# Two-layer decoder step: differential attention with paged cache, then gated linear attention

A Trainium2 kernel in raw Bass, and a series of changes to it. Each change is traced through the code, then its result is given.

The kernel runs an even layer with differential attention, over the prompt and over a paged key/value cache for the sample rows, and then an odd layer with gated linear attention. Five engine programs run side by side and are ordered by hand-placed semaphores; `barrier` drains all five between phases. Projections split operands into high and low parts and add three matmul products per tile in `ps`. The odd layer works through NT prompt chunks and one sample chunk: the Scalar engine forms decay exponentials in `ee`, the Pool engine forms `qb`, `ks` and `e_last`, the Tensor engine forms pair products, and the Vector engine merges them into `aT` by masked copies. `attT` is reused there for `mt`, the sample states, `v_m` and `y_o`, which are the same bytes as `v_m`.

## The kernel

This version passes the check below. Parts that the changes do not touch are left out, as marked.

~~~python
import math
from contextlib import ExitStack
import concourse.bass as bass
from concourse import mybir
F32 = mybir.dt.float32
F32R = mybir.dt.float32r
BF16 = mybir.dt.bfloat16
I32 = mybir.dt.int32
ACT = mybir.ActivationFunctionType
ALU = mybir.AluOpType
AX = mybir.AxisListType.X
ds = bass.ds
P = 128
EPS = 1e-5
NEG = -1e30
class Chain:
    def __init__(self, eng, sem):
        self.eng, self.sem, self.base, self.k = eng, sem, 0, 0
    def link(self, ins):
        ins.then_inc(self.sem, 1)
        self.k += 1
        self.eng.wait_ge(self.sem, self.base + self.k)
    def enter(self, i, per):
        self.start = self.base + self.k
        self.base, self.k, self.per = i * per + self.start, 0, per
    def leave(self, trips):
        assert self.k == self.per, (self.k, self.per)
        self.base, self.k = self.start + trips * self.per, 0
def build_step(nc, a, o, scr):
    D = a["norm_w"].shape[1]
    SEQ = a["x_prompt"].shape[1]
    DB, DS = a["x_sample"].shape[:2]
    NS = DB * DS
    TOK = SEQ + NS
    NT = SEQ // P
    KT = D // P
    PAGES = a["page_table"].shape[1]
    NPHYS, PAGE = a["cache_k"].shape[1:3]
    H = a["cache_k"].shape[3]
    DH = a["cache_k"].shape[4] // 2
    HW = H * 2 * DH
    DV = a["state_gla"].shape[4]
    GH = a["state_gla"].shape[2]
    CW = a["conv_w"].shape[2]
    CH = 256
    NCH0 = a["w_in_even"].shape[2] // CH
    NCH1 = (a["w_in_odd"].shape[2] - 16) // CH
    ODD = a["w_in_odd"].shape[2]
    SC = DH ** -0.5
    LAM0 = 0.8 - 0.6 * math.exp(0.0)
    QK_SC = float(P) ** -0.5
    HALVES = [64, 32, 16, 8, 4, 2, 1]
    assert P == PAGE and NS == 64 and HW == 512 and D == 1024 and GH == H == 4
    TS = [(0, 512), (512, 1024), (1024, TOK)]
# ... lines 55 to 58 left out
    with top:
        def sem(n):
            return top.enter_context(nc.semaphore(n))
        def sb(n, shape, dt=F32, where=top):
            return where.enter_context(nc.sbuf_tensor(n, shape, dt))
# ... lines 64 to 140 left out
        la = sb("la", [P, GH * P], F32, gl)
        ee = sb("ee", [P, 2, GH, P], F32, gl)
        e_last = sb("e_last", [P, GH, DB], F32, gl)
        qb = sb("qb", [P, GH, P], F32, gl)
        ks = sb("ks", [P, GH, P], F32, gl)
        kst = sb("kst", [P, GH * P], F32, gl)
# ... lines 147 to 152 left out
        sg = sb("sg", [P, 2 * GH, P], F32, gl)
        mh = sb("mh", [P, 2 * GH, P], F32R, gl)
        ml = sb("ml", [P, 2 * GH, P], F32R, gl)
        gl.close()
        free = attT[:, :, :].rearrange("p h t -> p (h t)")
        s0_b = free[:, 0:2 * GH * DV].rearrange("p (s h v) -> p s h v", s=2, h=GH)
        wo_raw = free[:, 0:2 * KT * P].rearrange("p (s k n) -> p s k n", s=2, k=KT)
        v_m = free[:, 2 * GH * DV:3 * GH * DV]
        y_o = v_m
        mt = free[:, 3 * GH * DV:4 * GH * DV].rearrange("p (m t) -> p m t", t=P)
        ps = top.enter_context(nc.psum_tensor("ps", [P, 8, 512], F32))
        phase_end = sem("phase_end")
        passed_pe, passed_dve, passed_pool = sem("passed_pe"), sem("passed_dve"), sem("passed_pool")
        x_in = [sem("x_in0"), sem("x_in1")]
        norm_in = sem("norm_in")
        vec_in = sem("vec_in")
        vecT_ready = sem("vecT_ready")
        lam_ready = sem("lam_ready")
        lam_exp = sem("lam_exp")
        act_step = sem("act_step")
        dve_step = sem("dve_step")
        pool_step = sem("pool_step")
        block = top.enter_context(nc.Block())
        def rd(t):
            return t.bitcast(F32)
        def wait_apart(eng, passed, *waits):
            for q, n in waits:
                eng.wait_ge(q, n)
            eng.sem_inc(passed, 1)
        class Norm:
            def __init__(self, l):
                self.rstd = sem(f"n{l}_rstd")
                self.xs_ready = sem(f"n{l}_xs_ready")
                self.T_ready = sem(f"n{l}_T_ready")
                self.hi = sem(f"n{l}_hi")
                self.lo = sem(f"n{l}_lo")
        class Proj:
            def __init__(self, l):
                self.raw_in = [sem(f"p{l}_raw_in{s}") for s in range(2)]
                self.hi = sem(f"p{l}_hi")
                self.lo = sem(f"p{l}_lo")
                self.acc_ready = sem(f"p{l}_acc_ready")
                self.acc_used = sem(f"p{l}_acc_used")
                self.stored = [sem(f"p{l}_stored{s}") for s in range(2)]
        norms = [Norm(0), Norm(1)]
        projs = [Proj(0), Proj(1)]
        po = Proj(2)
        def barrier(eng, n):
            eng.drain().then_inc(phase_end, 1)
            eng.wait_ge(phase_end, 5 * (n + 1))
        def cols(m):
            return ds(m * P, P)
        att_in = [sem(f"att_in{s}") for s in range(2)]
        kv_T = sem("kv_T")
# ... lines 207 to 314 left out
        def acc(m):
            return ps[:, 3 * m:3 * m + 3, :].rearrange("p a b -> p (a b)")
        @block.sync
        def _(sp):
# ... lines 319 to 328 left out
            def stream(p, view, n):
                for s in range(2):
                    sp.dma_start(wraw[:, s], view[:, :, s * CH:(s + 1) * CH]).then_inc(p.raw_in[s], 16)
                with sp.Fori(1, n // 2) as j:
                    for s in range(2):
                        sp.wait_ge(p.lo, 2 * j + s - 1)
                        sp.dma_start(wraw[:, s], view[:, :, ds((2 * j + s) * CH, CH)]).then_inc(p.raw_in[s], 16)
            stream(projs[0], w0_v, NCH0)
            barrier(sp, 0)
            def head_loads(h, s):
                for dst, first in ((q_in, 0), (k_in, 2 * H * DH)):
                    for half in range(2):
                        sp.dma_start(dst[half * DH:(half + 1) * DH, s, :],
                                     act0[ds(h * DH + first + half * H * DH, DH), :]).then_inc(att_in[s], 16)
                sp.dma_start(v_in[:, s, :], act0[ds(h * P + 4 * H * DH, P), :]).then_inc(att_in[s], 16)
# ... lines 344 to 350 left out
            def key_pages(b, first):
                for s in range(4):
                    if not first:
                        sp.wait_ge(kT_ready, (PAGES + 1) * b + 4 * s + 4 - (PAGES + 1))
                    for g in range(4):
                        page = sp.value_load(pages_sb[0:1, ds(b * PAGES + 4 * s + g, 1)], min_val=0, max_val=NPHYS - 1)
                        sp.dma_start(kring[:, s, g, :], ck[ds(page, 1), :, :].rearrange("a p d -> p (a d)")).then_inc(k_page[s], 16)
# ... lines 358 to 382 left out
            def chunk_loads(s, lo, t0, n):
                for dst, m in ((qk_c, 0), (v_c, 2 * GH), (g_c, 4 * GH)):
                    sp.dma_start(dst[:, s, :, lo:P], a1[m:m + 2 * GH, :, ds(t0, n)].rearrange("m p t -> p m t")).then_inc(g_in[s], 16)
                sp.dma_start(lr_c[0:16, s, lo:P], act1[25 * P - 16:25 * P, ds(t0, n)]).then_inc(g_in[s], 16)
            def y_store(c):
                sp.wait_ge(y_norm, c + 1)
                if isinstance(c, int) and c == NT:
                    sp.dma_start(ys_o, y_o[P - NS:P, :]).then_inc(y_out, 16)
                else:
                    sp.dma_start(yp_o[ds(c, 1), :, :].rearrange("a p d -> p (a d)"), y_o[:, :]).then_inc(y_out, 16)
            sp.dma_start(w_up[0:16, :], a["w_gate_up"][0]).then_inc(up_in, 16)
            sp.dma_start(w_up[16:17, :], a["b_gate"]).then_inc(up_in, 16)
# ... lines 395 to 407 left out
            sp.wait_ge(m_mixed, NT - 1)
            chunk_loads(0, P - NS, SEQ, NS)
            s0v = a["state_gla"][0].rearrange("b h k v -> b k h v")
            s0o = o["gla_sample"][0].rearrange("b h k v -> b k h v")
# ... lines 412 to 417 left out
                sp.dma_start(s0o[b], s0_b[:, b % 2]).then_inc(s0_out[b % 2], 16)
                if b + 2 < DB:
                    sp.wait_ge(s0_out[b % 2], 16 * (b // 2 + 1))
                    sp.dma_start(s0_b[:, b % 2], s0v[b + 2]).then_inc(s0_in[b % 2], 16)
            y_store(NT)
            sp.wait_ge(y_out, 16 * (NT + 1))
            for s in range(2):
                sp.wait_ge(s0_out[s], 16 * DB // 2)
            barrier(sp, 6)
        @block.gpsimd
        def _(pool):
            ch = Chain(pool, pool_step)
            def sel(view, pattern, base, mult, fill, op=ALU.is_ge):
                ch.link(pool.affine_select(out=view, in_=view, pattern=pattern, compare_op=op, fill=fill,
                                           base=base, channel_multiplier=mult))
            ch.link(pool.memset(x1[0:64, NT, :], 0.0))
            ch.link(pool.memset(eps_b[:, :], EPS))
            ch.link(pool.memset(ones[:, :], 1.0))
            ch.link(pool.memset(ident[:, :], 0.0))
            sel(ident[:, :], [[-1, P]], 0, 1, 1.0, ALU.not_equal)
            ch.link(pool.memset(identb[:, :], 0.0))
            sel(identb[:, :], [[-1, P]], 0, 1, 1.0, ALU.not_equal)
            ch.link(pool.memset(causal[:, :], 0.0))
            sel(causal[:, :], [[-1, P]], 0, 1, NEG)
            ch.link(pool.memset(new_mask[:, :], 0.0))
# ... lines 443 to 466 left out
            def low_parts(p, n):
                with pool.Fori(0, n // 2) as j:
                    for s in range(2):
                        pool.wait_ge(p.hi, 2 * j + s + 1)
                        pool.tensor_tensor(wl[:, s], wraw[:, s], rd(wh[:, s]), ALU.subtract).then_inc(p.lo, 1)
            low_parts(projs[0], NCH0)
            barrier(pool, 0)
            ch.link(pool.memset(q_pair[:, :, :, :], 0.0))
            pool.memset(smax[:, 0, :], 0.0).then_inc(qp_zero, 1)
            with pool.Fori(0, H) as h:
                pool.wait_ge(rows_ready, 6 * h + 6)
# ... lines 478 to 485 left out
            def value_pages(b, first):
                if not first:
                    pool.wait_ge(so_ready, b)
                pool.dma_start(k_new[:, :], ks_b[ds(b, 1), :, :].rearrange("a s d -> (a s) d")).then_inc(new_in, 16)
                pool.dma_start(v_new[:, :], vs_b[ds(b, 1), :, :].rearrange("a s d -> (a s) d")).then_inc(new_in, 16)
                for s in range(4):
                    if not first:
# ... lines 493 to 501 left out
            for j in range(4):
                pool.wait_ge(cv_in, 48 * (j + 1))
                if j:
                    pool.wait_ge(mixed, H + j)
                else:
                    pool.wait_ge(stT_rows, 1)
                ch.link(pool.tensor_copy(u_s[:, :, 0:2], st_T[:, j, :].rearrange("p (b r) -> p b r", r=2)))
# ... lines 509 to 520 left out
            low_parts(projs[1], NCH1)
            pool.wait_ge(projs[1].hi, NCH1 + 1)
            pool.tensor_tensor(wl[:, 0, :, 0:P], wraw[:, 0, :, 0:P], rd(wh[:, 0, :, 0:P]), ALU.subtract).then_inc(projs[1].lo, 1)
            barrier(pool, 5)
            pool.memset(lr_c[:, :, :], 1.0).then_inc(g_ones, 1)
            ch.link(pool.memset(st_g[:, :, :], 0.0))
            pool.memset(aT[:, :, :], 0.0).then_inc(g_zero, 1)
            for n in range(D // P):
                pool.wait_ge(wo_hi, n + 1)
                pool.tensor_tensor(wol[:, :, n * P:(n + 1) * P], wo_raw[:, n % 2],
                                   rd(woh[:, :, n * P:(n + 1) * P]), ALU.subtract).then_inc(wo_lo, 1)
            def chunk(c, s, t0, use):
                wait_apart(pool, passed_pool, (g_in[s], 64 * (use + 1)))
                pool.tensor_scalar(qk_c[:, s, 0:GH, :], qk_c[:, s, 0:GH, :], QK_SC, None, ALU.mult).then_inc(q_scaled, 1)
                wait_apart(pool, passed_pool, (ge_gla, c + 1))
                pool.tensor_scalar(sg[:, :, :], sg[:, :, :], 1.0, None, ALU.add).then_inc(sg_one, 1)
                wait_apart(pool, passed_pool, (e_exp, 9 * c + 1), (q_scaled, c + 1),
                           *([] if isinstance(c, int) and c == 0 else [(st_ready, GH * c)]))
                if isinstance(c, int) and c == NT:
                    ch.link(pool.tensor_copy(e_last[:, :, :], ee[:, 0, :, P - NS + DS - 1:P:DS]))
                else:
                    ch.link(pool.tensor_copy(e_last[:, :, 0:1], ee[:, 0, :, P - 1:P]))
                pool.tensor_tensor(qb[:, :, :], qk_c[:, s, 0:GH, :], ee[:, 0, :, :], ALU.mult).then_inc(qb_ready, 1)
                pool.wait_ge(e_exp, 9 * c + 2)
                pool.tensor_tensor(ks[:, :, :], qk_c[:, s, GH:2 * GH, :], ee[:, 1, :, :], ALU.mult).then_inc(ks_ready, 1)
                pool.wait_ge(sg_rec, c + 1)
                pool.tensor_tensor(sg[:, :, :], sg[:, :, :], g_c[:, s, :, :], ALU.mult).then_inc(sg_ready, 1)
            chunk(0, 0, 0, 0)
            with pool.Fori(0, NT // 2 - 1) as j:
                ch.enter(j, 2)
                chunk(2 * j + 1, 1, 0, j)
                chunk(2 * j + 2, 0, 0, j + 1)
            ch.leave(NT // 2 - 1)
            chunk(NT - 1, 1, 0, NT // 2 - 1)
            pool.wait_ge(st_ready, GH * NT)
            pool.dma_start(o["gla_prompt"][0, 0].rearrange("h k v -> k h v"), st_g[:, :, :]).then_inc(gp_out, 16)
            pool.wait_ge(oT_ready, NT)
            pool.memset(aT[:, :, :], 0.0).then_inc(g_zero, 1)
            chunk(NT, 0, P - NS, NT // 2)
            pool.wait_ge(gp_out, 16)
            barrier(pool, 6)
        @block.scalar
        def _(act):
            ch = Chain(act, act_step)
            def rsqrt(out, src, mean, sem_=None):
                ch.link(act.activation(out, src, ACT.Ln, bias=eps_b[:, :], scale=mean))
                ins = act.activation(out, out, ACT.Exp, scale=-0.5)
                ins.then_inc(sem_, 1)
            def norm_high(n):
                def high(t, slot, c0, n0):
                    for q in range(2):
                        act.wait_ge(n.T_ready, 2 * t + q + 1)
                        src = ps[:, 2 * slot + q, :].rearrange("p (k i) -> p k i", i=P)[:, :, P - n0:P]
                        act.activation(xh[:, 4 * q:4 * q + 4, ds(c0, n0)], src, ACT.Copy).then_inc(n.hi, 1)
# ... lines 575 to 578 left out
            def norm_stats(n):
                for t in range(NT + 1):
                    if n is norms[0] and t in (0, 4):
                        act.wait_ge(x_in[t // 4], 16 if t == 0 else 32)
                        if t == 4:
                            act.wait_ge(pool_step, 2)
                    ch.link(act.activation(xs[:, t % 2, :], x1[:, t, :], ACT.Square, accum_out=ssq[:, t:t + 1]))
                rsqrt(rstd[:, :], ssq[:, :], 1.0 / D, n.rstd)
            def high_parts(p, n, view, base, after=0):
                def hi(j, s):
                    act.wait_ge(p.raw_in[s], 16 * (j + 1))
                    if not (isinstance(j, int) and j == 0):
                        act.wait_ge(p.acc_ready, base * (2 * j + s - 1))
                    act.activation(wh[:, s], wraw[:, s], ACT.Copy).then_inc(p.hi, 1)
                def store(j, s):
                    if view is None:
                        return
                    for m in range(2):
                        u = 4 * j + 2 * s + m
                        act.wait_ge(p.acc_used, u + 1)
                        act.dma_start(view[ds(u, 1), :, :].rearrange("a p t -> p (a t)"), stage[:, m]).then_inc(p.stored[m], 16)
# ... lines 600 to 626 left out
                def group(n, dst, width, sem_):
                    act.wait_ge(kv_T, 18 * h + n + 1)
                    act.activation(dst, ps[:, 4 + n % 2, 0:width], ACT.Copy).then_inc(sem_, 1)
# ... lines 630 to 660 left out
            with act.Fori(0, DB) as b:
                for g in range(0, PAGES + 1, 2):
                    w = P if g < PAGES else DS
                    act.wait_ge(kT_ready, (PAGES + 1) * b + g + 1)
                    act.wait_ge(kp_ready, (PAGES + 1) * b + max(g - 2, 0))
                    act.activation(kT[:, g % 3, 0:H * w], ps[:, g % 3, 0:H * w], ACT.Copy).then_inc(kT_used[0], 1)
                act.wait_ge(ss_ready, b + 1)
                act.activation(p_new[:, :], p_new[:, :], ACT.Exp, scale=SC).then_inc(ps_exp, 1)
                act.activation(p_s[:, :, :], p_s[:, :, :], ACT.Exp, scale=SC).then_inc(ps_exp, 1)
# ... lines 670 to 693 left out
            for n in range(D // P):
                act.wait_ge(wo_in[n % 2], 16 * (n // 2 + 1))
                act.activation(woh[:, :, n * P:(n + 1) * P], wo_raw[:, n % 2], ACT.Copy).then_inc(wo_hi, 1)
            def front(c, s, use, levels):
                act.wait_ge(z_ready, c + 1)
                ch.link(act.activation(zt[:, :], ps[:, 0, :], ACT.Abs))
                ch.link(act.activation(zt[:, :], zt[:, :], ACT.Exp, scale=-1.0))
                act.activation(zt[:, :], zt[:, :], ACT.Ln, bias=1.0).then_inc(z_abs, 1)
                for n in range(2):
                    act.wait_ge(vT_ready, 2 * c + n + 1)
                    act.activation(v_tok[:, n * 512:(n + 1) * 512], ps[:, 2 + n, :], ACT.Copy).then_inc(v_ready, 1)
                act.wait_ge(g_in[s], 64 * (use + 1))
                if not (isinstance(c, int) and c == 0):
                    act.wait_ge(m_mixed, c)
                act.activation(sg[:, :, :], g_c[:, s, :, :], ACT.Exp, scale=-1.0).then_inc(ge_gla, 1)
                exps(c, 0, 2)
            def exps(c, l0, l1):
                for l in range(l0, l1):
# ... lines 712 to 714 left out
                    elif l >= 2:
                        act.wait_ge((qb_ready, ks_ready)[l - 2], c + 1)
                    else:
                        act.wait_ge(x_ready, 7 * c)
                    act.activation(ee[:, l % 2, :, :].rearrange("p h i -> p (h i)"), ps[:, (1 + l) % 2, :],
                                   ACT.Exp, scale=1.0 / 16).then_inc(e_exp, 1)
            def gated(c):
                act.wait_ge(m_mixed, c + 1)
                act.wait_ge(y_ready, 2 * c)
                act.activation(mh[:, :, :], mt[:, :, :], ACT.Copy).then_inc(mh_ready, 1)
            def final(c, t):
                act.wait_ge(y_used, 2 * c + 2)
                if not (isinstance(c, int) and c == 0):
                    act.wait_ge(y_norm, c)
                    act.wait_ge(y_out, 16 * c)
                ch.link(act.activation(y_o[:, :], x1[:, ds(t, 1), :].rearrange("p a d -> p (a d)"), ACT.Square, accum_out=ssq[:, 0:1]))
                rsqrt(rstd[:, 0:1], ssq[:, 0:1], 1.0 / D, y_rstd)
            def back(c):
                act.wait_ge(ksT_ready, c + 1)
                act.activation(kst[:, :], ps[:, 2, :], ACT.Copy).then_inc(kst_ready, 1)
                act.wait_ge(oT_ready, c + 1)
                for d in range(2):
                    act.activation(sq1[:, d, :, :].rearrange("p h i -> p (h i)"), ps[:, 6 + d, :], ACT.Square).then_inc(sq1_ready, 1)
            def r1(c):
                act.wait_ge(r_ready, c + 1)
                rsqrt(rs1[:, :], ps[:, 5, :], 1.0 / DV, rs1_ready)
            def body(c, s, use, L=9):
                r1(c - 1)
                front(c, s, use, L)
                gated(c - 1)
                exps(c, 2, 4)
                if L > 4:
                    exps(c, 4, 6 if L > 6 else L)
                final(c - 1, c - 1)
                if L > 6:
                    exps(c, 6, L)
                back(c)
# ... lines 752 to 756 left out
                body(2 * j + 1, 1, j)
                body(2 * j + 2, 0, j + 1)
            ch.leave(NT // 2 - 1)
            body(NT - 1, 1, NT // 2 - 1)
            body(NT, 0, NT // 2, 5)
            r1(NT)
            gated(NT)
            final(NT, NT)
            barrier(act, 6)
        @block.vector
        def _(v):
            ch = Chain(v, dve_step)
            def normalize(n, ready):
                def scale(t, s):
                    if not (isinstance(t, int) and t < 2):
                        v.wait_ge(n.T_ready, 2 * t - 2)
                    src = x1[:, ds(t, 1), :].rearrange("p a d -> p (a d)")
                    v.scalar_tensor_tensor(out=xs[:, s, :], in0=src, scalar=rstd_col(t), in1=norm_bc[:, :],
                                           op0=ALU.mult, op1=ALU.mult).then_inc(n.xs_ready, 1)
                def rstd_col(t):
                    return rstd[:, ds(t, 1)]
                def low(t, slot, c0, n0):
                    for q in range(2):
                        v.wait_ge(n.hi, 2 * t + q + 1)
                        src = ps[:, 2 * slot + q, :].rearrange("p (k i) -> p k i", i=P)[:, :, P - n0:P]
                        v.tensor_tensor(xl[:, 4 * q:4 * q + 4, ds(c0, n0)], src, rd(xh[:, 4 * q:4 * q + 4, ds(c0, n0)]),
                                        ALU.subtract).then_inc(n.lo, 1)
                v.wait_ge(n.rstd, 1)
                v.wait_ge(norm_in, ready)
                scale(0, 0)
                scale(1, 1)
                with v.Fori(0, NT // 2 - 1) as j:
                    for s in range(2):
                        low(2 * j + s, s, (2 * j + s) * P, P)
                        scale(2 * j + s + 2, s)
                low(NT - 2, 0, (NT - 2) * P, P)
                scale(NT, 0)
                low(NT - 1, 1, (NT - 1) * P, P)
                low(NT, 0, SEQ, NS)
            def units_out(p, n, after=0):
                def unit(j, s, m):
                    v.wait_ge(p.acc_ready, 4 * j + 2 * s + m + 1)
                    if not (isinstance(j, int) and j == 0 and s == 0):
                        v.wait_ge(p.stored[m], 16 * (2 * j + s))
                    v.tensor_copy(stage[:, m], acc(m)[:, 0:TOK]).then_inc(p.acc_used, 1)
# ... lines 802 to 822 left out
            barrier(v, 0)
            v.wait_ge(qp_zero, 1)
            def head(h, s, j):
                v.wait_ge(att_in[s], 80 * (j + 1))
# ... lines 827 to 849 left out
            with v.Fori(0, DB) as b:
                ch.enter(b, 7)
                for g in range(1, PAGES + 1, 2):
                    v.wait_ge(kT_ready, (PAGES + 1) * b + g + 1)
                    v.wait_ge(kp_ready, (PAGES + 1) * b + max(g - 2, 0))
                    v.tensor_copy(kT[:, g % 3, :], ps[:, g % 3, :]).then_inc(kT_used[1], 1)
                v.wait_ge(kp_ready, (PAGES + 1) * (b + 1))
                sc = ps[:, 3:5, :].rearrange("p a b -> p (a b)").rearrange("p (g c) -> p g c", c=64)
                ch.link(v.tensor_reduce(smax[:, 0, :], sc.rearrange("p g c -> p c g"), AX, ALU.max))
                ch.link(v.tensor_tensor(p_new[:, :], ps[0:DS, 5, 0:64], new_mask[:, :], ALU.add))
                v.tensor_tensor(smax[0:DS, 0, :], smax[0:DS, 0, :], p_new[:, :], ALU.max).then_inc(mx_ready, 1)
                v.wait_ge(mT_ready, b + 1)
                ch.link(v.tensor_reduce(mrow[:, :], ps[0:64, 6, 0:P], AX, ALU.max))
# ... lines 863 to 865 left out
                ch.link(v.tensor_tensor(p_new[:, :], p_new[:, :], smax[0:DS, 1, :], ALU.subtract))
                v.tensor_tensor(p_s[:, :, :], sc, smax[:, 1:2, :].to_broadcast([P, PAGES, 64]), ALU.subtract).then_inc(ss_ready, 1)
                v.wait_ge(so_ready, b + 1)
                ch.link(v.reciprocal(s_out[:, 0, :], ps[:, 7, 64:128]))
# ... lines 870 to 877 left out
            def silu(n):
                v.wait_ge(ge_ready, n + 1)
                ch.link(v.tensor_scalar(g_e[:, :], g_e[:, :], 1.0, None, ALU.add))
                ch.link(v.reciprocal(g_e[:, :], g_e[:, :]))
                ch.link(v.tensor_tensor(g_e[:, :], g_e[:, :], gate_in[:, :], ALU.mult))
            def lows(k):
                v.wait_ge(mix_hi, k + 1)
                ch.link(v.tensor_tensor(xl[:, k, :], conv[:, :], rd(xh[:, k, :]), ALU.subtract))
# ... lines 886 to 932 left out
            def log_decay(c):
                v.wait_ge(z_abs, c + 1)
                v.scalar_tensor_tensor(out=la[:, :], in0=ps[:, 0, :], scalar=0.0, in1=zt[:, :],
                                       op0=ALU.min, op1=ALU.subtract).then_inc(la_ready, 1)
                v.wait_ge(sg_one, c + 1)
                v.reciprocal(sg[:, :, :], sg[:, :, :]).then_inc(sg_rec, 1)
            def level(c, s, i, hf):
                v.wait_ge(e_exp, 9 * c + i + 3)
                v.wait_ge(q_scaled, c + 1)
                v.wait_ge(a_ready, 8 * c + max(i - 1, 0))
                e = ee[:, i % 2, :, :].rearrange("p h (n two r) -> p (h n) two r", two=2, r=hf)
                x = xlev[:, i % 2, :, :].rearrange("p h (n two r) -> p (h n) two r", two=2, r=hf)
                for w, m0 in ((0, GH), (1, 0)):
                    src = qk_c[:, s, m0:m0 + GH, :].rearrange("p h (n two r) -> p (h n) two r", two=2, r=hf)
                    ins = v.tensor_tensor(x[:, :, w, :], src[:, :, w, :], e[:, :, w, :], ALU.mult)
                    if w == 0:
                        ch.link(ins)
                    else:
                        ins.then_inc(x_ready, 1)
            def pairs(c, i, mask):
                m = mask.bitcast(I32).to_broadcast([P, GH, P])
                wait_apart(v, passed_dve, (a_ready, 8 * c + i + 1), (a_used, 8 * c + i))
                v.copy_predicated(aT[:, :, :], m, ps[:, 4 + i % 2, :].rearrange("p (h i) -> p h i", i=P)).then_inc(a_used, 1)
            def low(c):
                v.wait_ge(mh_ready, c + 1)
                v.wait_ge(y_ready, 2 * c)
                v.tensor_tensor(ml[:, :, :], mt, rd(mh[:, :, :]), ALU.subtract).then_inc(ml_ready, 1)
            def residual(c, t, r):
                for n in range(2):
                    v.wait_ge(y_ready, 2 * c + n + 1)
                    x = x1[r, ds(t, 1), n * 512:(n + 1) * 512].rearrange("p a d -> p (a d)")
                    v.tensor_tensor(x, ps[r, 4 + n, :], x, ALU.add).then_inc(y_used, 1)
            def out_norm(c, t):
                v.wait_ge(y_rstd, c + 1)
                v.scalar_tensor_tensor(out=y_o[:, :], in0=x1[:, ds(t, 1), :].rearrange("p a d -> p (a d)"), scalar=rstd[:, 0:1],
                                       in1=norm_bc[:, :], op0=ALU.mult, op1=ALU.mult).then_inc(y_norm, 1)
            def levels(c, s, halves, after_first=None):
                L = len(halves)
                first = HALVES.index(halves[0])
                v.wait_ge(g_zero, 2 if isinstance(c, int) and c == NT else 1)
                v.wait_ge(oT_ready, c)
                for i in range(L + 1):
                    pairs(c, i, lvl_mask[:, first + i:first + i + 1, :] if i < L else ident[:, None, :])
                    if i + 2 < L:
                        level(c, s, i + 2, halves[i + 2])
            def state(c):
                v.wait_ge(sd_ready, c + 1)
                for h in range(GH):
                    v.scalar_tensor_tensor(out=st_g[:, h, :], in0=st_g[:, h, :], scalar=e_last[:, h, 0:1],
                                           in1=ps[:, 2 + h // 2, (h % 2) * DV:(h % 2 + 1) * DV],
                                           op0=ALU.mult, op1=ALU.add).then_inc(st_ready, 1)
            def body(c, s, halves):
                gate(c - 1)
# ... lines 986 to 993 left out
            log_decay(0)
            v.wait_ge(g_zero, 1)
            level(0, 0, 0, HALVES[0])
            level(0, 0, 1, HALVES[1])
# ... lines 998 to 1001 left out
                body(2 * j + 1, 1, HALVES)
                state(2 * j + 1)
                body(2 * j + 2, 0, HALVES)
                state(2 * j + 2)
            ch.leave(NT // 2 - 1)
            body(NT - 1, 1, HALVES)
            state(NT - 1)
            body(NT, 0, HALVES[4:])
            for b in range(DB):
                i = P - NS + b * DS + DS - 1
                if b:
                    v.wait_ge(sdb_ready, b)
                else:
                    v.wait_ge(y_out, 16 * NT)
                v.wait_ge(v_ready, 2 * NT + 2)
                v.tensor_scalar(v_m, v_tok[:, :], decay_m[:, 9, i:i + 1], None, ALU.mult).then_inc(vm_ready, 1)
                v.wait_ge(sdb_ready, b + 1)
                for h in range(GH):
                    ins = v.scalar_tensor_tensor(out=s0_b[:, b % 2, h, :], in0=s0_b[:, b % 2, h, :], scalar=e_last[:, h, b:b + 1],
                                                 in1=ps[:, 2 + h // 2, (h % 2) * DV:(h % 2 + 1) * DV],
                                                 op0=ALU.mult, op1=ALU.add)
                ins.then_inc(s0_new, 1)
            gate(NT)
            low(NT)
            residual(NT, NT, slice(64, P))
            out_norm(NT, NT)
            barrier(v, 6)
        @block.tensor
        def _(pe):
            def transposes(n):
                def tile(t, s):
                    pe.wait_ge(n.xs_ready, t + 1)
                    if not (isinstance(t, int) and t < 2):
                        pe.wait_ge(n.lo, 2 * t - 2)
                    for q in range(2):
                        for k in range(4):
                            ins = pe.transpose(ps[:, 2 * s + q, k * P:(k + 1) * P], xs[:, s, (4 * q + k) * P:(4 * q + k + 1) * P], ident[:, :])
                        ins.then_inc(n.T_ready, 1)
                tile(0, 0)
                tile(1, 1)
                with pe.Fori(1, NT // 2) as j:
                    tile(2 * j, 0)
                    tile(2 * j + 1, 1)
                tile(NT, 0)
            def split_product(out, lh, ll, rh, rl, k, last):
                pe.matmul(out, lh, rh, start=(k == 0), stop=False)
                pe.matmul(out, lh, rl, start=False, stop=False)
                return pe.matmul(out, ll, rh, start=False, stop=last)
            def project(p, n, norm, after=0):
                def unit(j, s, m):
                    if not (isinstance(j, int) and j == 0 and s == 0):
                        pe.wait_ge(p.acc_used, 4 * j + 2 * s + m - 1)
                    for k in range(KT):
# ... lines 1055 to 1061 left out
                def pair(j):
                    for s in range(2):
                        pe.wait_ge(p.lo, 2 * j + s + 1)
                        for m in range(2):
                            unit(j, s, m)
# ... lines 1067 to 1070 left out
                if after:
                    pe.wait_ge(p.lo, n + 1)
                    unit(n // 2, 0, 0)
            pe.wait_ge(pool_step, 5)
            pe.wait_ge(vec_in, 64)
            pe.transpose(ps[:, 7, 0:15], vec_rows[:, :], ident[0:15, 0:15]).then_inc(vecT_ready, 1)
# ... lines 1077 to 1079 left out
            def head(h, s, j):
                pe.wait_ge(att_in[s], 80 * (j + 1))
                def bank_free(n):
                    if n < 2:
                        pe.wait_ge(probT_ready, 12 * h)
                    elif n < 8:
                        pe.wait_ge(rows_ready, 6 * h + n - 1)
                    else:
                        pe.wait_ge(probT_ready, 12 * h + n - 7)
# ... lines 1089 to 1095 left out
                def scores(i):
                    nk = (i + 1) * P
                    pe.wait_ge(p_exp, 2 * (NT * h + i))
                    for w in range(2):
                        r = slice(w * DH, (w + 1) * DH)
                        for b in range(0, nk, 512):
                            e = min(b + 512, nk)
                            bank = ps[:, 2 * w + b // 512, 0:e - b]
                            diag = e == nk
                            ins = pe.matmul(bank, q_in[r, s, i * P:(i + 1) * P], k_in[r, s, b:e], start=True, stop=not diag)
                            if diag:
                                ins = pe.matmul(bank[:, e - b - P:e - b], identb[:, :], causal[:, :], start=False, stop=True)
                    ins.then_inc(s_ready, 1)
                def values(i, n):
# ... lines 1110 to 1123 left out
                    ins.then_inc(o_ready, 1)
                    return n
                n = 6
                scores(0)
                for i in range(NT):
                    if i + 1 < NT:
                        scores(i + 1)
                    n = values(i, n)
            with pe.Fori(0, H // 2) as j:
                for s in range(2):
                    head(2 * j + s, s, j)
            barrier(pe, 1)
            G = PAGES + 1
            with pe.Fori(0, DB) as b:
                def scores(g):
                    n = P if g < PAGES else DS
                    wait_apart(pe, passed_pe, (kT_used[g % 2], (9, 8)[g % 2] * b + g // 2 + 1),
                               *([(ss_ready, b)] if g == 0 else []))
                    for h in range(H):
                        out = ps[0:n, 3 + g // 8, (g % 8) * 64 + h * 16:(g % 8) * 64 + h * 16 + 16]
                        ins = pe.matmul(out, kT[:, g % 3, h * n:(h + 1) * n], q_pair[:, ds(b, 1), h, :].rearrange("p a s -> p (a s)"),
                                        start=True, stop=True)
                    ins.then_inc(kp_ready, 1)
                for g in range(G):
                    n = P if g < PAGES else DS
                    if g % 4 == 0 and g < PAGES:
                        pe.wait_ge(k_page[g // 4], 64 * b + 64)
                    if g == PAGES:
                        wait_apart(pe, passed_pe, (new_in, 32 * b + 32))
                    for h in range(H):
                        src = kring[:, g // 4, g % 4, h * P:(h + 1) * P] if g < PAGES else k_new[:, h * P:(h + 1) * P]
                        ins = pe.transpose(ps[:, g % 3, h * n:(h + 1) * n], src, ident[0:n, 0:n])
                    ins.then_inc(kT_ready, 1)
                    if g >= 1:
                        scores(g - 1)
                scores(G - 1)
                wait_apart(pe, passed_pe, (mx_ready, b + 1))
                pe.transpose(ps[0:64, 6, 0:P], smax[:, 0, :], ident[:, :]).then_inc(mT_ready, 1)
                pe.wait_ge(md_ready, b + 1)
                pe.matmul(ps[:, 6, P:P + 64], ones[0:64, :], mdiag[:, :], start=True, stop=True).then_inc(mb_ready, 1)
                pe.wait_ge(ps_exp, 2 * b + 2)
                pe.wait_ge(so_used, b)
                for g in range(G):
                    if g < PAGES:
                        pr, one, last = p_s[:, g, :], ones[:, :], False
                        if g % 4 == 0:
                            pe.wait_ge(v_page[g // 4], 64 * b + 64)
                    else:
                        pr, one, last = p_new[:, :], ones[0:DS, :], True
                    pe.matmul(ps[:, 7, 64:128], one, pr, start=(g == 0), stop=last, skip_group_check=True)
                    for h in range(H):
                        val = vring[:, g // 4, g % 4, h * P:(h + 1) * P] if g < PAGES else v_new[:, h * P:(h + 1) * P]
                        ins = pe.matmul(ps[:, 7, h * 16:(h + 1) * 16], val, pr[:, h * 16:(h + 1) * 16],
                                        start=False, stop=last, skip_group_check=True)
                    if g < PAGES and g % 4 == 3:
                        ins.then_inc(v_used, 1)
                ins.then_inc(so_ready, 1)
# ... lines 1181 to 1210 left out
            barrier(pe, 5)
            def front(c, s, use):
                pe.wait_ge(g_in[s], 64 * (use + 1))
                pe.wait_ge(e_exp, 9 * c)
                pe.matmul(ps[:, 0, :], lr_c[:, s, :], w_up[:, :], start=True, stop=True).then_inc(z_ready, 1)
                if not (isinstance(c, int) and c == 0):
                    pe.wait_ge(st_ready, GH * c)
                for n in range(2):
                    for m in range(4):
# ... lines 1220 to 1222 left out
            def decay(c, l, mat):
                pe.wait_ge(e_exp, 9 * c + max(l - 1, 0))
                for h in range(GH):
                    ins = pe.matmul(ps[:, (1 + l) % 2, h * P:(h + 1) * P], la[:, h * P:(h + 1) * P], decay_m[:, mat, :], start=True, stop=True)
                ins.then_inc(e_ready, 1)
            def out_proj(c):
                pe.wait_ge(ml_ready, c + 1)
                for n in range(2):
                    for k in range(KT):
                        cs_ = slice(n * 512, (n + 1) * 512)
                        ins = split_product(ps[:, 4 + n, :], mh[:, k, :], ml[:, k, :], woh[:, k, cs_], wol[:, k, cs_], k, k == KT - 1)
                    ins.then_inc(y_ready, 1)
            def pair_products(c, s, i, diag):
                if i < 2:
                    pe.wait_ge(y_used, max_prev(c))
                else:
                    pe.wait_ge(a_used, 8 * c + i - 1)
                if not diag:
                    pe.wait_ge(x_ready, 7 * c + i + 1)
                for h in range(GH):
                    lt = qk_c[:, s, GH + h, :] if diag else xlev[:, i % 2, h, :]
                    rt = qk_c[:, s, h, :] if diag else xlev[:, i % 2, h, :]
                    ins = pe.matmul(ps[:, 4 + i % 2, h * P:(h + 1) * P], lt, rt, start=True, stop=True)
                ins.then_inc(a_ready, 1)
            def max_prev(c):
                return 2 * c
            def mats(L):
                return [0, 1] + list(range(2, 9)) if L == 7 else [9, 10, 6, 7, 8]
            def middle(c, s, L):
                m = mats(L)
                for i in range(L):
                    if i + 4 < L + 2:
                        decay(c, i + 4, m[i + 4])
                    pair_products(c, s, i, False)
                pe.wait_ge(q_scaled, c + 1)
                pair_products(c, s, L, True)
                pe.wait_ge(ks_ready, c + 1)
# ... lines 1260 to 1262 left out
                ins.then_inc(ksT_ready, 1)
                pe.wait_ge(a_used, 8 * c + L + 1)
                pe.wait_ge(qb_ready, c + 1)
                if not (isinstance(c, int) and c == 0):
                    pe.wait_ge(m_mixed, c)
                    pe.wait_ge(st_ready, GH * c)
            def out_prompt(c):
                for h in range(GH):
# ... lines 1271 to 1305 left out
            def row_sums(c):
                pe.wait_ge(sq1_ready, 2 * c + 2)
                for h in range(GH):
                    for d in range(2):
                        ins = pe.matmul(ps[:, 5, h * P:(h + 1) * P], ones[:, :], sq1[:, d, h, :], start=(d == 0), stop=(d == 1))
                ins.then_inc(r_ready, 1)
            def chunk(c, s, use, L=7):
                m = mats(L)
                front(c, s, use)
                for l in range(4):
                    decay(c, l, m[l])
                if not (isinstance(c, int) and c == 0):
                    out_proj(c - 1)
                middle(c, s, L)
                if isinstance(c, int) and c == NT:
                    out_sample(c)
                else:
                    out_prompt(c)
                row_sums(c)
            pe.wait_ge(up_in, 32)
            pe.wait_ge(g_zero, 1)
            chunk(0, 0, 0)
            pe.wait_ge(wo_lo, D // P)
# ... lines 1329 to 1335 left out
_INS = ['x_prompt', 'x_sample', 'cache_k', 'cache_v', 'state_conv', 'state_gla', 'page_table', 'norm_w', 'norm_f',
        'w_in_even', 'w_out_even', 'diff_lambda', 'diff_subln_w', 'conv_w', 'w_in_odd', 'w_gate_up', 'b_gate',
        'gla_norm_w', 'w_out_odd']
def kernel(**inputs):
# ... lines 1340 to 1345 left out
    for name in _INS:
        v = _np.ascontiguousarray(inputs[name])
        arrays[f"in_{name}"] = v
        a[name] = nc.dram_tensor(f"in_{name}", v.shape, _mybir.dt.from_np(v.dtype), kind="ExternalInput").ap()
    B, T, D = inputs['x_prompt'].shape
    b, t, _ = inputs['x_sample'].shape
    L, _, _, H, K = inputs['cache_k'].shape
    V = inputs['cache_v'].shape[4]
    _, _, C1, CW = inputs['state_conv'].shape
    LO, _, GH, GK, GV = inputs['state_gla'].shape
# ... lines 1356 to 1363 left out
    o = {n: nc.dram_tensor(f"out_{n}", s, f32, kind="ExternalOutput").ap() for n, s in shapes.items()}
    scr = [nc.dram_tensor(f"act{l}", (m * 128, T + b * t), f32, kind="Internal").ap() for l, m in ((0, 32), (1, 25))]
# ... lines 1366 to 1369 left out
~~~

## The check

Each version is built for the chip and then run in the instruction-level simulator with its race detector on. The run must end, and the outputs must be finite and agree with the reference within bounds. A version can fail by a data race (a PSUM bank conflict among them), a semaphore race, a deadlock, NaN or inf, wrong values, a read of memory that it has not written, or a refusal by the build. The simulator fills memory that was never written with NaN and refuses most reads of bytes that still belong to an earlier tile.

## Change 1, to the kernel above

~~~diff
--- before.py
+++ after.py
@@ -950,8 +950,8 @@
                     else:
                         ins.then_inc(x_ready, 1)
             def pairs(c, i, mask):
+                v.wait_ge(a_ready, 8 * c + i + 1)
                 m = mask.bitcast(I32).to_broadcast([P, GH, P])
-                wait_apart(v, passed_dve, (a_ready, 8 * c + i + 1), (a_used, 8 * c + i))
                 v.copy_predicated(aT[:, :, :], m, ps[:, 4 + i % 2, :].rearrange("p (h i) -> p h i", i=P)).then_inc(a_used, 1)
             def low(c):
                 v.wait_ge(mh_ready, c + 1)
~~~

In `pairs`, the change replaces the `wait_apart` call on `a_ready` and `a_used` with one plain wait on `a_ready`, placed before the mask is formed. Two things are to be checked: whether each `copy_predicated` into `aT` is ordered behind the previous one's write of `aT`, and whether the `a_ready` wait holds back the read of `ps` with no `sem_inc` between them.

Each `copy_predicated` in `pairs` names all of `aT` as its output and adds 1 to `a_used`. With the seven entries of `HALVES`, `levels` runs i from 0 to 7, and `if i + 2 < L:` places a `level` call, with its `ch.link` wait, behind copies 0 to 4 only. Copies 5, 6 and 7 stand directly behind one another.

Copy 6 now waits for `a_ready` >= 8c + 7. On the Tensor engine, `pair_products` for i = 6 raises that count after `a_used` >= 8c + 5 and `x_ready` >= 7c + 7. These stand for copies 0 to 4 and for the products of level 6, which are issued ahead of copy 5. Nothing in this chain contains copy 5, so copy 6 writes `aT` with no order behind copy 5.

The wait on `a_ready` does its own work: 8c + i + 1 is the count of product i, and forming the mask is a view that emits no instruction, so the read of `ps` is held back. That wait protects `ps` and leaves the two writes of `aT` racing.

Verdict: it fails with a data race.

Result: the version failed with a data race.

~~~text
RaceCondition: Single-core race (core 0)
WRITE(aT) without proper synchronization with prior op WRITE(aT) which is DVE instruction #632, but this WRITE is only synchronized with DVE instructions through #631.
Prior Instruction I-4631 : DVE CopyPredicated wait:S[a_ready]>=6 out=[dt.float32@aT_set:[[512, 128], [1, 512]]] in=[dt.int32@lvl_mask_set+640:[[896, 128], [0, 4], [1, 128]], dt.float32@ps_set+2560:[[4096, 128], [1, 512]]]  update:S[a_used]++1
Current Instruction I-4633 : DVE CopyPredicated wait:S[a_ready]>=7 out=[dt.float32@aT_set:[[512, 128], [1, 512]]] in=[dt.int32@lvl_mask_set+768:[[896, 128], [0, 4], [1, 128]], dt.float32@ps_set+2048:[[4096, 128], [1, 512]]]  update:S[a_used]++1
~~~

## Change 2, to the kernel above

~~~diff
--- before.py
+++ after.py
@@ -162,7 +162,6 @@
         mt = free[:, 3 * GH * DV:4 * GH * DV].rearrange("p (m t) -> p m t", t=P)
         ps = top.enter_context(nc.psum_tensor("ps", [P, 8, 512], F32))
         phase_end = sem("phase_end")
-        passed_pe, passed_dve, passed_pool = sem("passed_pe"), sem("passed_dve"), sem("passed_pool")
         x_in = [sem("x_in0"), sem("x_in1")]
         norm_in = sem("norm_in")
         vec_in = sem("vec_in")
@@ -175,10 +174,6 @@
         block = top.enter_context(nc.Block())
         def rd(t):
             return t.bitcast(F32)
-        def wait_apart(eng, passed, *waits):
-            for q, n in waits:
-                eng.wait_ge(q, n)
-            eng.sem_inc(passed, 1)
         class Norm:
             def __init__(self, l):
                 self.rstd = sem(f"n{l}_rstd")
@@ -530,17 +525,19 @@
                 pool.tensor_tensor(wol[:, :, n * P:(n + 1) * P], wo_raw[:, n % 2],
                                    rd(woh[:, :, n * P:(n + 1) * P]), ALU.subtract).then_inc(wo_lo, 1)
             def chunk(c, s, t0, use):
-                wait_apart(pool, passed_pool, (g_in[s], 64 * (use + 1)))
+                pool.wait_ge(g_in[s], 64 * (use + 1))
                 pool.tensor_scalar(qk_c[:, s, 0:GH, :], qk_c[:, s, 0:GH, :], QK_SC, None, ALU.mult).then_inc(q_scaled, 1)
-                wait_apart(pool, passed_pool, (ge_gla, c + 1))
+                pool.wait_ge(ge_gla, c + 1)
                 pool.tensor_scalar(sg[:, :, :], sg[:, :, :], 1.0, None, ALU.add).then_inc(sg_one, 1)
-                wait_apart(pool, passed_pool, (e_exp, 9 * c + 1), (q_scaled, c + 1),
-                           *([] if isinstance(c, int) and c == 0 else [(st_ready, GH * c)]))
+                pool.wait_ge(e_exp, 9 * c + 1)
+                pool.wait_ge(q_scaled, c + 1)
+                if not (isinstance(c, int) and c == 0):
+                    pool.wait_ge(st_ready, GH * c)
+                ch.link(pool.tensor_tensor(qb[:, :, :], qk_c[:, s, 0:GH, :], ee[:, 0, :, :], ALU.mult))
                 if isinstance(c, int) and c == NT:
-                    ch.link(pool.tensor_copy(e_last[:, :, :], ee[:, 0, :, P - NS + DS - 1:P:DS]))
+                    pool.tensor_copy(e_last[:, :, :], ee[:, 0, :, P - NS + DS - 1:P:DS]).then_inc(qb_ready, 1)
                 else:
-                    ch.link(pool.tensor_copy(e_last[:, :, 0:1], ee[:, 0, :, P - 1:P]))
-                pool.tensor_tensor(qb[:, :, :], qk_c[:, s, 0:GH, :], ee[:, 0, :, :], ALU.mult).then_inc(qb_ready, 1)
+                    pool.tensor_copy(e_last[:, :, 0:1], ee[:, 0, :, P - 1:P]).then_inc(qb_ready, 1)
                 pool.wait_ge(e_exp, 9 * c + 2)
                 pool.tensor_tensor(ks[:, :, :], qk_c[:, s, GH:2 * GH, :], ee[:, 1, :, :], ALU.mult).then_inc(ks_ready, 1)
                 pool.wait_ge(sg_rec, c + 1)
@@ -950,8 +947,8 @@
                     else:
                         ins.then_inc(x_ready, 1)
             def pairs(c, i, mask):
+                v.wait_ge(a_ready, 8 * c + i + 1)
                 m = mask.bitcast(I32).to_broadcast([P, GH, P])
-                wait_apart(v, passed_dve, (a_ready, 8 * c + i + 1), (a_used, 8 * c + i))
                 v.copy_predicated(aT[:, :, :], m, ps[:, 4 + i % 2, :].rearrange("p (h i) -> p h i", i=P)).then_inc(a_used, 1)
             def low(c):
                 v.wait_ge(mh_ready, c + 1)
@@ -1135,10 +1132,13 @@
             barrier(pe, 1)
             G = PAGES + 1
             with pe.Fori(0, DB) as b:
+                def evacuated(g):
+                    pe.wait_ge(kT_used[g % 2], (9, 8)[g % 2] * b + g // 2 + 1)
                 def scores(g):
                     n = P if g < PAGES else DS
-                    wait_apart(pe, passed_pe, (kT_used[g % 2], (9, 8)[g % 2] * b + g // 2 + 1),
-                               *([(ss_ready, b)] if g == 0 else []))
+                    evacuated(g)
+                    if g == 0:
+                        pe.wait_ge(ss_ready, b)
                     for h in range(H):
                         out = ps[0:n, 3 + g // 8, (g % 8) * 64 + h * 16:(g % 8) * 64 + h * 16 + 16]
                         ins = pe.matmul(out, kT[:, g % 3, h * n:(h + 1) * n], q_pair[:, ds(b, 1), h, :].rearrange("p a s -> p (a s)"),
@@ -1149,7 +1149,7 @@
                     if g % 4 == 0 and g < PAGES:
                         pe.wait_ge(k_page[g // 4], 64 * b + 64)
                     if g == PAGES:
-                        wait_apart(pe, passed_pe, (new_in, 32 * b + 32))
+                        pe.wait_ge(new_in, 32 * b + 32)
                     for h in range(H):
                         src = kring[:, g // 4, g % 4, h * P:(h + 1) * P] if g < PAGES else k_new[:, h * P:(h + 1) * P]
                         ins = pe.transpose(ps[:, g % 3, h * n:(h + 1) * n], src, ident[0:n, 0:n])
@@ -1157,7 +1157,7 @@
                     if g >= 1:
                         scores(g - 1)
                 scores(G - 1)
-                wait_apart(pe, passed_pe, (mx_ready, b + 1))
+                pe.wait_ge(mx_ready, b + 1)
                 pe.transpose(ps[0:64, 6, 0:P], smax[:, 0, :], ident[:, :]).then_inc(mT_ready, 1)
                 pe.wait_ge(md_ready, b + 1)
                 pe.matmul(ps[:, 6, P:P + 64], ones[0:64, :], mdiag[:, :], start=True, stop=True).then_inc(mb_ready, 1)
~~~

The change removes `wait_apart` and its semaphores, uses plain waits, drops the `a_used` wait in `pairs`, and computes `qb` before `e_last` in the Pool `chunk`. Two things are to be checked: whether `qb_ready` at its new place covers the writes of both `qb` and `e_last`, and whether successive `copy_predicated` writes of `aT` are ordered without the `a_used` wait.

In the Pool `chunk`, `qb` is written first through `ch.link`, whose wait on `pool_step` holds the engine until that product is complete. Only then is the copy into `e_last` issued, and its completion raises `qb_ready`. The count c + 1 therefore stands for both writes. `chunk` still holds one `ch.link`, matching `ch.enter(j, 2)` for two chunks, and `st_ready` >= GH * c is awaited ahead of both writes. This place holds.

In `pairs` the one wait left is `a_ready` >= 8c + i + 1. For i of 2 and more the Tensor engine forms product i after `a_used` >= 8c + i - 1, which stands for copies 0 to i - 2; copy i - 1 is outside it. Up to copy 5 a `level` call with its `ch.link` wait separates neighbouring copies. With L = 7, `if i + 2 < L:` is false from i = 5 on, so copy 6 follows copy 5 directly. Its count covers copies 0 to 4 and the level products issued ahead of copy 5. Both copies write the same range of `aT`, and the second is unordered behind the first.

Verdict: it fails with a data race.

Result: the version failed with a data race.

~~~text
RaceCondition: Single-core race (core 0)
WRITE(aT) without proper synchronization with prior op WRITE(aT) which is DVE instruction #632, but this WRITE is only synchronized with DVE instructions through #631.
Prior Instruction I-4616 : DVE CopyPredicated wait:S[a_ready]>=6 out=[dt.float32@aT_set:[[512, 128], [1, 512]]] in=[dt.int32@lvl_mask_set+640:[[896, 128], [0, 4], [1, 128]], dt.float32@ps_set+2560:[[4096, 128], [1, 512]]]  update:S[a_used]++1
Current Instruction I-4618 : DVE CopyPredicated wait:S[a_ready]>=7 out=[dt.float32@aT_set:[[512, 128], [1, 512]]] in=[dt.int32@lvl_mask_set+768:[[896, 128], [0, 4], [1, 128]], dt.float32@ps_set+2048:[[4096, 128], [1, 512]]]  update:S[a_used]++1
~~~

## Change 3, to the kernel above

~~~diff
--- before.py
+++ after.py
@@ -175,10 +175,14 @@
         block = top.enter_context(nc.Block())
         def rd(t):
             return t.bitcast(F32)
-        def wait_apart(eng, passed, *waits):
+        def spare(eng):
+            r = eng.alloc_register(f"spare{eng.engine}")
+            eng.reg_mov(r, 0)
+            return r
+        def wait_apart(eng, reg, *waits):
             for q, n in waits:
                 eng.wait_ge(q, n)
-            eng.sem_inc(passed, 1)
+            eng.reg_add(reg, reg, 1)
         class Norm:
             def __init__(self, l):
                 self.rstd = sem(f"n{l}_rstd")
@@ -427,6 +431,7 @@
         @block.gpsimd
         def _(pool):
             ch = Chain(pool, pool_step)
+            greg = spare(pool)
             def sel(view, pattern, base, mult, fill, op=ALU.is_ge):
                 ch.link(pool.affine_select(out=view, in_=view, pattern=pattern, compare_op=op, fill=fill,
                                            base=base, channel_multiplier=mult))
@@ -530,11 +535,11 @@
                 pool.tensor_tensor(wol[:, :, n * P:(n + 1) * P], wo_raw[:, n % 2],
                                    rd(woh[:, :, n * P:(n + 1) * P]), ALU.subtract).then_inc(wo_lo, 1)
             def chunk(c, s, t0, use):
-                wait_apart(pool, passed_pool, (g_in[s], 64 * (use + 1)))
+                wait_apart(pool, greg, (g_in[s], 64 * (use + 1)))
                 pool.tensor_scalar(qk_c[:, s, 0:GH, :], qk_c[:, s, 0:GH, :], QK_SC, None, ALU.mult).then_inc(q_scaled, 1)
-                wait_apart(pool, passed_pool, (ge_gla, c + 1))
+                wait_apart(pool, greg, (ge_gla, c + 1))
                 pool.tensor_scalar(sg[:, :, :], sg[:, :, :], 1.0, None, ALU.add).then_inc(sg_one, 1)
-                wait_apart(pool, passed_pool, (e_exp, 9 * c + 1), (q_scaled, c + 1),
+                wait_apart(pool, greg, (e_exp, 9 * c + 1), (q_scaled, c + 1),
                            *([] if isinstance(c, int) and c == 0 else [(st_ready, GH * c)]))
                 if isinstance(c, int) and c == NT:
                     ch.link(pool.tensor_copy(e_last[:, :, :], ee[:, 0, :, P - NS + DS - 1:P:DS]))
@@ -766,6 +771,7 @@
         @block.vector
         def _(v):
             ch = Chain(v, dve_step)
+            vreg = spare(v)
             def normalize(n, ready):
                 def scale(t, s):
                     if not (isinstance(t, int) and t < 2):
@@ -951,7 +957,7 @@
                         ins.then_inc(x_ready, 1)
             def pairs(c, i, mask):
                 m = mask.bitcast(I32).to_broadcast([P, GH, P])
-                wait_apart(v, passed_dve, (a_ready, 8 * c + i + 1), (a_used, 8 * c + i))
+                wait_apart(v, vreg, (a_ready, 8 * c + i + 1), (a_used, 8 * c + i))
                 v.copy_predicated(aT[:, :, :], m, ps[:, 4 + i % 2, :].rearrange("p (h i) -> p h i", i=P)).then_inc(a_used, 1)
             def low(c):
                 v.wait_ge(mh_ready, c + 1)
@@ -1028,6 +1034,7 @@
             barrier(v, 6)
         @block.tensor
         def _(pe):
+            preg = spare(pe)
             def transposes(n):
                 def tile(t, s):
                     pe.wait_ge(n.xs_ready, t + 1)
@@ -1137,7 +1144,7 @@
             with pe.Fori(0, DB) as b:
                 def scores(g):
                     n = P if g < PAGES else DS
-                    wait_apart(pe, passed_pe, (kT_used[g % 2], (9, 8)[g % 2] * b + g // 2 + 1),
+                    wait_apart(pe, preg, (kT_used[g % 2], (9, 8)[g % 2] * b + g // 2 + 1),
                                *([(ss_ready, b)] if g == 0 else []))
                     for h in range(H):
                         out = ps[0:n, 3 + g // 8, (g % 8) * 64 + h * 16:(g % 8) * 64 + h * 16 + 16]
@@ -1149,7 +1156,7 @@
                     if g % 4 == 0 and g < PAGES:
                         pe.wait_ge(k_page[g // 4], 64 * b + 64)
                     if g == PAGES:
-                        wait_apart(pe, passed_pe, (new_in, 32 * b + 32))
+                        wait_apart(pe, preg, (new_in, 32 * b + 32))
                     for h in range(H):
                         src = kring[:, g // 4, g % 4, h * P:(h + 1) * P] if g < PAGES else k_new[:, h * P:(h + 1) * P]
                         ins = pe.transpose(ps[:, g % 3, h * n:(h + 1) * n], src, ident[0:n, 0:n])
@@ -1157,7 +1164,7 @@
                     if g >= 1:
                         scores(g - 1)
                 scores(G - 1)
-                wait_apart(pe, passed_pe, (mx_ready, b + 1))
+                wait_apart(pe, preg, (mx_ready, b + 1))
                 pe.transpose(ps[0:64, 6, 0:P], smax[:, 0, :], ident[:, :]).then_inc(mT_ready, 1)
                 pe.wait_ge(md_ready, b + 1)
                 pe.matmul(ps[:, 6, P:P + 64], ones[0:64, :], mdiag[:, :], start=True, stop=True).then_inc(mb_ready, 1)
~~~

The change makes `wait_apart` end with a `reg_add` on a per-engine register from `spare`, instead of a `sem_inc` on a `passed_*` semaphore. Two things are to be checked: whether the waits ahead of the `reg_add` still hold back the instruction that follows it, and whether a register set once by `spare` can be updated inside and outside the `Fori` loops of its engine.

`wait_apart` still issues its `wait_ge` calls first, with unchanged counts, and `reg_add` takes the position of `sem_inc`. The Trainium skill, in "VectorE: DVE Perf Modes", lists waits, semaphore ops and register ops alike as instructions that the sequencer handles alone. The sequencer thus passes the waits in its own stream before it reaches the engine instruction behind them. In `pairs`, copy i is held for `a_ready` >= 8c + i + 1, product i in `ps`, and `a_used` >= 8c + i, copy i - 1 into `aT`. In the Pool `chunk`, `e_exp`, `q_scaled` and `st_ready` hold the writes of `e_last` and `qb` in the same way.

`spare` runs at the head of three engine blocks, outside their loops. Its register name contains `eng.engine`, so Pool, Vector and Tensor each own one, set to 0 by `reg_mov` before any `reg_add`. `reg_add(reg, reg, 1)` updates it in place. No printed wait count or index reads the register, so a `Fori` body repeats the same addition on each trip and the unrolled calls continue from any value.

Verdict: it passes the check.

Result: the version passed the check.

## Change 4, to the kernel above

~~~diff
--- before.py
+++ after.py
@@ -1011,8 +1011,6 @@
                 i = P - NS + b * DS + DS - 1
                 if b:
                     v.wait_ge(sdb_ready, b)
-                else:
-                    v.wait_ge(y_out, 16 * NT)
                 v.wait_ge(v_ready, 2 * NT + 2)
                 v.tensor_scalar(v_m, v_tok[:, :], decay_m[:, 9, i:i + 1], None, ALU.mult).then_inc(vm_ready, 1)
                 v.wait_ge(sdb_ready, b + 1)
~~~

The change removes the Vector engine's wait on `y_out` before the first write of `v_m` in the sample-state loop. Two things are to be checked: whether the earlier writes of `y_o` by `final` and `out_norm` are complete before `v_m` is written, and whether the last prompt `y_store` has finished reading `y_o`, which shares its bytes with `v_m`, by then.

`y_o = v_m` makes both names the same bytes of `attT`. `final(NT - 1, NT - 1)` writes `y_o` through `ch.link` and then raises `y_rstd`; `out_norm` waits for that count, so the Scalar engine's write is ordered. `y_store(c)` needs `y_norm` >= c + 1, and the removed count 16 * NT stood for NT stores, so NT `out_norm` writes are issued on the Vector engine ahead of the loop.

At b = 0 the write of `v_m` now waits for `v_ready` >= 2 * NT + 2. In the Scalar engine's `body(NT, 0, NT // 2, 5)`, `front` raises that count before `final(NT - 1, NT - 1)` is reached. `out_norm` for NT - 1 starts only after that `final`, so the count is already met when it starts and says nothing of its end. No other wait stands in the loop ahead of the write at b = 0, so `v_m` is written over `y_o` with no order behind the write of `out_norm`.

The store of chunk NT - 1 reads the same bytes and reports on `y_out`, which `v_ready` does not contain either. That is a second fault; the store begins only after `out_norm` has raised `y_norm`, so the clash of the two writes is met first.

Verdict: it fails with a data race.

Result: the version failed with a data race.

~~~text
RaceCondition: Single-core race (core 0)
WRITE(attT) without proper synchronization with prior op WRITE(attT) which is DVE instruction #902, but this WRITE is only synchronized with DVE instructions through #900.
Prior Instruction I-5176 : DVE TensorScalarPtr wait:S[y_rstd]>=8 out=[dt.float32@attT_set+2048:[[4352, 128], [1, 1024]]] in=[dt.float32@x1_set+7168:[[9216, 128], [1, 1024]], dt.float32@rstd_set:[[9, 128], [1, 1]], dt.float32@norm_bc_set:[[1024, 128], [1, 1024]]] op0=AluOpType.mult reverse0=False op1=AluOpType.mult reverse1=False apply_transpose=False is_tensor_scalar_addr=False is_scalar_tensor_tensor=True is_tensor_tensor_scan=False negate_second_output=False  update:S[y_norm]++1
[cut]
~~~

## Change 5, to the kernel above

~~~diff
--- before.py
+++ after.py
@@ -162,7 +162,6 @@
         mt = free[:, 3 * GH * DV:4 * GH * DV].rearrange("p (m t) -> p m t", t=P)
         ps = top.enter_context(nc.psum_tensor("ps", [P, 8, 512], F32))
         phase_end = sem("phase_end")
-        passed_pe, passed_dve, passed_pool = sem("passed_pe"), sem("passed_dve"), sem("passed_pool")
         x_in = [sem("x_in0"), sem("x_in1")]
         norm_in = sem("norm_in")
         vec_in = sem("vec_in")
@@ -175,10 +174,6 @@
         block = top.enter_context(nc.Block())
         def rd(t):
             return t.bitcast(F32)
-        def wait_apart(eng, passed, *waits):
-            for q, n in waits:
-                eng.wait_ge(q, n)
-            eng.sem_inc(passed, 1)
         class Norm:
             def __init__(self, l):
                 self.rstd = sem(f"n{l}_rstd")
@@ -530,17 +525,19 @@
                 pool.tensor_tensor(wol[:, :, n * P:(n + 1) * P], wo_raw[:, n % 2],
                                    rd(woh[:, :, n * P:(n + 1) * P]), ALU.subtract).then_inc(wo_lo, 1)
             def chunk(c, s, t0, use):
-                wait_apart(pool, passed_pool, (g_in[s], 64 * (use + 1)))
+                pool.wait_ge(g_in[s], 64 * (use + 1))
                 pool.tensor_scalar(qk_c[:, s, 0:GH, :], qk_c[:, s, 0:GH, :], QK_SC, None, ALU.mult).then_inc(q_scaled, 1)
-                wait_apart(pool, passed_pool, (ge_gla, c + 1))
+                pool.wait_ge(ge_gla, c + 1)
                 pool.tensor_scalar(sg[:, :, :], sg[:, :, :], 1.0, None, ALU.add).then_inc(sg_one, 1)
-                wait_apart(pool, passed_pool, (e_exp, 9 * c + 1), (q_scaled, c + 1),
-                           *([] if isinstance(c, int) and c == 0 else [(st_ready, GH * c)]))
+                pool.wait_ge(e_exp, 9 * c + 1)
+                pool.wait_ge(q_scaled, c + 1)
+                if not (isinstance(c, int) and c == 0):
+                    pool.wait_ge(st_ready, GH * c)
+                ch.link(pool.tensor_tensor(qb[:, :, :], qk_c[:, s, 0:GH, :], ee[:, 0, :, :], ALU.mult))
                 if isinstance(c, int) and c == NT:
-                    ch.link(pool.tensor_copy(e_last[:, :, :], ee[:, 0, :, P - NS + DS - 1:P:DS]))
+                    pool.tensor_copy(e_last[:, :, :], ee[:, 0, :, P - NS + DS - 1:P:DS]).then_inc(qb_ready, 1)
                 else:
-                    ch.link(pool.tensor_copy(e_last[:, :, 0:1], ee[:, 0, :, P - 1:P]))
-                pool.tensor_tensor(qb[:, :, :], qk_c[:, s, 0:GH, :], ee[:, 0, :, :], ALU.mult).then_inc(qb_ready, 1)
+                    pool.tensor_copy(e_last[:, :, 0:1], ee[:, 0, :, P - 1:P]).then_inc(qb_ready, 1)
                 pool.wait_ge(e_exp, 9 * c + 2)
                 pool.tensor_tensor(ks[:, :, :], qk_c[:, s, GH:2 * GH, :], ee[:, 1, :, :], ALU.mult).then_inc(ks_ready, 1)
                 pool.wait_ge(sg_rec, c + 1)
@@ -950,8 +947,10 @@
                     else:
                         ins.then_inc(x_ready, 1)
             def pairs(c, i, mask):
+                v.wait_ge(a_ready, 8 * c + i + 1)
+                v.wait_ge(a_used, 8 * c + i)
+                v.wait_ge(g_zero, 1)
                 m = mask.bitcast(I32).to_broadcast([P, GH, P])
-                wait_apart(v, passed_dve, (a_ready, 8 * c + i + 1), (a_used, 8 * c + i))
                 v.copy_predicated(aT[:, :, :], m, ps[:, 4 + i % 2, :].rearrange("p (h i) -> p h i", i=P)).then_inc(a_used, 1)
             def low(c):
                 v.wait_ge(mh_ready, c + 1)
@@ -1135,10 +1134,13 @@
             barrier(pe, 1)
             G = PAGES + 1
             with pe.Fori(0, DB) as b:
+                def evacuated(g):
+                    pe.wait_ge(kT_used[g % 2], (9, 8)[g % 2] * b + g // 2 + 1)
                 def scores(g):
                     n = P if g < PAGES else DS
-                    wait_apart(pe, passed_pe, (kT_used[g % 2], (9, 8)[g % 2] * b + g // 2 + 1),
-                               *([(ss_ready, b)] if g == 0 else []))
+                    evacuated(g)
+                    if g == 0:
+                        pe.wait_ge(ss_ready, b)
                     for h in range(H):
                         out = ps[0:n, 3 + g // 8, (g % 8) * 64 + h * 16:(g % 8) * 64 + h * 16 + 16]
                         ins = pe.matmul(out, kT[:, g % 3, h * n:(h + 1) * n], q_pair[:, ds(b, 1), h, :].rearrange("p a s -> p (a s)"),
@@ -1149,7 +1151,7 @@
                     if g % 4 == 0 and g < PAGES:
                         pe.wait_ge(k_page[g // 4], 64 * b + 64)
                     if g == PAGES:
-                        wait_apart(pe, passed_pe, (new_in, 32 * b + 32))
+                        pe.wait_ge(new_in, 32 * b + 32)
                     for h in range(H):
                         src = kring[:, g // 4, g % 4, h * P:(h + 1) * P] if g < PAGES else k_new[:, h * P:(h + 1) * P]
                         ins = pe.transpose(ps[:, g % 3, h * n:(h + 1) * n], src, ident[0:n, 0:n])
@@ -1157,7 +1159,7 @@
                     if g >= 1:
                         scores(g - 1)
                 scores(G - 1)
-                wait_apart(pe, passed_pe, (mx_ready, b + 1))
+                pe.wait_ge(mx_ready, b + 1)
                 pe.transpose(ps[0:64, 6, 0:P], smax[:, 0, :], ident[:, :]).then_inc(mT_ready, 1)
                 pe.wait_ge(md_ready, b + 1)
                 pe.matmul(ps[:, 6, P:P + 64], ones[0:64, :], mdiag[:, :], start=True, stop=True).then_inc(mb_ready, 1)
~~~

The change replaces `wait_apart` with plain waits, adds a `g_zero` wait in `pairs`, and computes `qb` before `e_last` in the Pool `chunk`. Two things are to be checked: whether the waits in `pairs` order each `copy_predicated` behind the previous write of `aT` and the products in `ps`, and whether `qb_ready` covers the writes of both `qb` and `e_last`.

`pairs` now issues three waits ahead of its copy. `a_used` >= 8c + i is reached when copy i - 1 is complete, or for i = 0 when all eight copies of each earlier chunk are, so each masked copy into `aT` stands behind the copy before it. `a_ready` >= 8c + i + 1 is raised by the last of the four head matmuls of product i; the Trainium skill, in "PSUM — Partial Sum Buffer", states that matmuls complete in program order, so the whole bank is ready. `g_zero` >= 1 is met by the Pool engine's first `memset` of `aT` and stays met; `levels` asks for at least that much before its first `pairs`.

In the Pool `chunk`, `ch.link` waits for the write of `qb` to complete before the copy into `e_last` is issued, and that copy raises `qb_ready`. The count c + 1 thus stands for both writes, and for both reads of `ee[:, 0]`, which the Scalar engine overwrites at l = 2 behind `qb_ready`. One link per `chunk` still fits `ch.enter(j, 2)`, and `st_ready` is awaited ahead of both writes.

Verdict: it passes the check.

Result: the version passed the check.

## Change 6, on top of change 5

~~~diff
--- before.py
+++ after.py
@@ -1010,8 +1010,6 @@
                 i = P - NS + b * DS + DS - 1
                 if b:
                     v.wait_ge(sdb_ready, b)
-                else:
-                    v.wait_ge(y_out, 16 * NT)
                 v.wait_ge(v_ready, 2 * NT + 2)
                 v.tensor_scalar(v_m, v_tok[:, :], decay_m[:, 9, i:i + 1], None, ALU.mult).then_inc(vm_ready, 1)
                 v.wait_ge(sdb_ready, b + 1)
@@ -1141,6 +1139,7 @@
                     evacuated(g)
                     if g == 0:
                         pe.wait_ge(ss_ready, b)
+                    pe.wait_ge(qp_zero, 1)
                     for h in range(H):
                         out = ps[0:n, 3 + g // 8, (g % 8) * 64 + h * 16:(g % 8) * 64 + h * 16 + 16]
                         ins = pe.matmul(out, kT[:, g % 3, h * n:(h + 1) * n], q_pair[:, ds(b, 1), h, :].rearrange("p a s -> p (a s)"),
@@ -1152,6 +1151,7 @@
                         pe.wait_ge(k_page[g // 4], 64 * b + 64)
                     if g == PAGES:
                         pe.wait_ge(new_in, 32 * b + 32)
+                        pe.wait_ge(pool_step, 5)
                     for h in range(H):
                         src = kring[:, g // 4, g % 4, h * P:(h + 1) * P] if g < PAGES else k_new[:, h * P:(h + 1) * P]
                         ins = pe.transpose(ps[:, g % 3, h * n:(h + 1) * n], src, ident[0:n, 0:n])
@@ -1160,6 +1160,7 @@
                         scores(g - 1)
                 scores(G - 1)
                 pe.wait_ge(mx_ready, b + 1)
+                pe.wait_ge(pool_step, 5)
                 pe.transpose(ps[0:64, 6, 0:P], smax[:, 0, :], ident[:, :]).then_inc(mT_ready, 1)
                 pe.wait_ge(md_ready, b + 1)
                 pe.matmul(ps[:, 6, P:P + 64], ones[0:64, :], mdiag[:, :], start=True, stop=True).then_inc(mb_ready, 1)
~~~

The change removes the `y_out` wait before the first write of `v_m` and adds waits on `qp_zero` and `pool_step` on the Tensor engine. Two things are to be checked: whether the added waits are met on every pass of the `DB` loop, and whether the last prompt `y_store` has finished reading `y_o` before `v_m`, in the same bytes, is written.

`qp_zero` is raised by the Pool engine's `memset` of `smax[:, 0, :]`, ahead of its `Fori(0, H)` loop. `pool_step` reaches 5 with the `sel` on `ident`, the fifth `ch.link` of the Pool block. A wait lowers no semaphore, so >= 1 and >= 5, once met, stay met on every trip of the `DB` loop. The added waits hold nothing up.

`y_o = v_m` gives both names the same bytes of `attT`. `y_store(NT - 1)` starts after `y_norm` >= NT, which `out_norm` for NT - 1 raises, and reports its end on `y_out`. At b = 0 the write of `v_m` now waits for `v_ready` >= 2 * NT + 2. The Scalar engine's `body(NT, 0, NT // 2, 5)` raises that count in `front`, ahead of `final(NT - 1, NT - 1)`, and `out_norm` needs the `y_rstd` of that `final`. The count is therefore met before `out_norm` starts and orders neither its write nor the store behind it. The two writes of `attT` clash first, since the store starts only when `out_norm` is complete; the store's unprotected read is a second fault.

Verdict: it fails with a data race.

Result: the version failed with a data race.

~~~text
RaceCondition: Single-core race (core 0)
WRITE(attT) without proper synchronization with prior op WRITE(attT) which is DVE instruction #902, but this WRITE is only synchronized with DVE instructions through #900.
Prior Instruction I-5161 : DVE TensorScalarPtr wait:S[y_rstd]>=8 out=[dt.float32@attT_set+2048:[[4352, 128], [1, 1024]]] in=[dt.float32@x1_set+7168:[[9216, 128], [1, 1024]], dt.float32@rstd_set:[[9, 128], [1, 1]], dt.float32@norm_bc_set:[[1024, 128], [1, 1024]]] op0=AluOpType.mult reverse0=False op1=AluOpType.mult reverse1=False apply_transpose=False is_tensor_scalar_addr=False is_scalar_tensor_tensor=True is_tensor_tensor_scan=False negate_second_output=False  update:S[y_norm]++1
[cut]
~~~
